# A change to a kernel

A Trainium2 kernel in Tile. Each change is traced through the code before it is run; then its result is given, and at the end why.

## The reference

~~~python
import jax, jax.numpy as jnp
from jax import lax
import numpy as np
D_MODEL = 1024
BATCH = 1
SEQ = 1024
DEPTH = 2
N_MIXERS = 2
HEAD_DIM = 64
N_Q_HEADS = D_MODEL // HEAD_DIM
N_KV_HEADS = N_Q_HEADS // 4
GROUP = N_Q_HEADS // N_KV_HEADS
Q_DIM = N_Q_HEADS * HEAD_DIM
KV_DIM = N_KV_HEADS * HEAD_DIM
QKV_DIM = Q_DIM + 2 * KV_DIM
WINDOW = 128
BLOCK = 128
ROT_DIM = HEAD_DIM // 4
ROPE_THETA = 500000.0
NEG_INF = -1e30
HGRN_DK = 128
HGRN_HEADS = D_MODEL // HGRN_DK
HGRN_DV = D_MODEL // HGRN_HEADS
CHUNK = 64
D_FF = 4 * D_MODEL
NORM_EPS = 1e-5
N_ATTN_LAYERS = (DEPTH + N_MIXERS - 1) // N_MIXERS
N_HGRN_LAYERS = DEPTH // N_MIXERS
kernel_name = "hybrid_swa_sink_hgrn2_sqrelu"
def rmsnorm(x, gain):
    xf = x.astype(jnp.float32)
    y = xf * lax.rsqrt(jnp.mean(jnp.square(xf), axis=-1, keepdims=True) + NORM_EPS)
    return (y * gain.astype(jnp.float32)).astype(x.dtype)
def rotary_tables(positions):
    inv_freq = ROPE_THETA ** (-jnp.arange(0, ROT_DIM, 2, dtype=jnp.float32) / ROT_DIM)
    ang = positions.astype(jnp.float32)[..., None] * inv_freq
    return jnp.cos(ang), jnp.sin(ang)
def apply_partial_rotary(x, cos, sin):
    half = ROT_DIM // 2
    cos = cos.astype(x.dtype)
    sin = sin.astype(x.dtype)
    x1 = x[..., :half]
    x2 = x[..., half:ROT_DIM]
    return jnp.concatenate([x1 * cos - x2 * sin, x2 * cos + x1 * sin, x[..., ROT_DIM:]], axis=-1)
def sliding_window_attention(h, positions, w_qkv, b_qkv, sinks, w_o):
    bsz, seq, _ = h.shape
    nb = seq // BLOCK
    qkv = h @ w_qkv + b_qkv
    q = qkv[..., :Q_DIM].reshape(bsz, seq, N_KV_HEADS, GROUP, HEAD_DIM)
    k = qkv[..., Q_DIM:Q_DIM + KV_DIM].reshape(bsz, seq, N_KV_HEADS, HEAD_DIM)
    v = qkv[..., Q_DIM + KV_DIM:].reshape(bsz, seq, N_KV_HEADS, HEAD_DIM)
    cos, sin = rotary_tables(positions)
    q = apply_partial_rotary(q, cos[:, :, None, None, :], sin[:, :, None, None, :])
    k = apply_partial_rotary(k, cos[:, :, None, :], sin[:, :, None, :])
    qb = q.reshape(bsz, nb, BLOCK, N_KV_HEADS, GROUP, HEAD_DIM)
    def band(t):
        tp = jnp.pad(t, ((0, 0), (BLOCK, 0), (0, 0), (0, 0)))
        tp = tp.reshape(bsz, nb + 1, BLOCK, N_KV_HEADS, HEAD_DIM)
        return jnp.concatenate([tp[:, :-1], tp[:, 1:]], axis=2)
    kb = band(k)
    vb = band(v)
    scores = jnp.einsum('bnqkgd,bnskd->bnkgqs', qb, kb).astype(jnp.float32) * (HEAD_DIM ** -0.5)
    qi = jnp.arange(BLOCK)[:, None]
    kj = jnp.arange(2 * BLOCK)[None, :]
    delta = qi + BLOCK - kj
    key_pos = jnp.arange(nb)[:, None, None] * BLOCK + kj[None] - BLOCK
    mask = (delta >= 0) & (delta < WINDOW) & (key_pos >= 0)
    scores = jnp.where(mask[None, :, None, None], scores, NEG_INF)
    sink = sinks.astype(jnp.float32).reshape(1, 1, N_KV_HEADS, GROUP, 1, 1)
    m = jnp.maximum(jnp.max(scores, axis=-1, keepdims=True), sink)
    e = jnp.exp(scores - m)
    probs = e / (jnp.sum(e, axis=-1, keepdims=True) + jnp.exp(sink - m))
    out = jnp.einsum('bnkgqs,bnskd->bnqkgd', probs.astype(vb.dtype), vb)
    return out.reshape(bsz, seq, Q_DIM) @ w_o
def hgrn2_recurrence(h, lower_bound, w_in, g_norm, w_o):
    bsz, seq, _ = h.shape
    nc = seq // CHUNK
    q, f, i, g = jnp.split(h @ w_in, 4, axis=-1)
    q = jax.nn.silu(q.astype(jnp.float32))
    lb = lower_bound.astype(jnp.float32)
    forget = lb + (1.0 - lb) * jax.nn.sigmoid(f.astype(jnp.float32))
    k = 1.0 - forget
    log_f = jnp.log(forget)
    def to_chunks(t, d):
        return t.reshape(bsz, nc, CHUNK, HGRN_HEADS, d).transpose(1, 0, 3, 2, 4)
    xs = (to_chunks(q, HGRN_DK), to_chunks(k, HGRN_DK),
          to_chunks(i.astype(jnp.float32), HGRN_DV), to_chunks(log_f, HGRN_DK))
    causal = jnp.tril(jnp.ones((CHUNK, CHUNK), dtype=bool))
    def chunk_step(state, inp):
        qc, kc, vc, lc = inp
        b = jnp.cumsum(lc, axis=2)
        o_inter = jnp.einsum('bhtd,bhde->bhte', qc * jnp.exp(b), state)
        diff = b[:, :, :, None, :] - b[:, :, None, :, :]
        decay = jnp.exp(jnp.where(causal[None, None, :, :, None], diff, -jnp.inf))
        scores = jnp.einsum('bhtd,bhtsd,bhsd->bhts', qc, decay, kc)
        o_intra = jnp.einsum('bhts,bhse->bhte', scores, vc)
        b_last = b[:, :, -1]
        new_state = jnp.exp(b_last)[..., None] * state + jnp.einsum(
            'bhsd,bhse->bhde', kc * jnp.exp(b_last[:, :, None, :] - b), vc)
        return new_state, o_inter + o_intra
    state0 = jnp.zeros((bsz, HGRN_HEADS, HGRN_DK, HGRN_DV), jnp.float32)
    _, o = lax.scan(chunk_step, state0, xs)
    o = o.transpose(1, 0, 3, 2, 4).reshape(bsz, seq, HGRN_HEADS * HGRN_DV)
    o = rmsnorm(o, g_norm) * jax.nn.silu(g.astype(jnp.float32))
    return o.astype(h.dtype) @ w_o
def sqrelu_mlp(h, w_up, w_down):
    return jnp.square(jax.nn.relu(h @ w_up)) @ w_down
def setup_inputs(seed: int = 0) -> dict:
    key = jax.random.key(seed)
    ks = jax.random.split(key, 16)
    f32 = jnp.float32
    def nrm(k, shape, scale):
        return jax.random.normal(k, shape, f32) * scale
    x = jax.random.normal(ks[0], (BATCH, SEQ, D_MODEL), f32)
    positions = jnp.broadcast_to(jnp.arange(SEQ, dtype=jnp.int32)[None, :], (BATCH, SEQ))
    return {
        "x": x,
        "positions": positions,
        "mix_norm": 1.0 + nrm(ks[1], (DEPTH, D_MODEL), 0.02),
        "mlp_norm": 1.0 + nrm(ks[2], (DEPTH, D_MODEL), 0.02),
        "final_norm": 1.0 + nrm(ks[3], (D_MODEL,), 0.02),
        "attn_w_qkv": nrm(ks[4], (N_ATTN_LAYERS, D_MODEL, QKV_DIM), D_MODEL ** -0.5),
        "attn_b_qkv": nrm(ks[5], (N_ATTN_LAYERS, QKV_DIM), 0.02),
        "attn_sinks": nrm(ks[6], (N_ATTN_LAYERS, N_Q_HEADS), 0.5),
        "attn_w_o": nrm(ks[7], (N_ATTN_LAYERS, Q_DIM, D_MODEL), Q_DIM ** -0.5),
        "hgrn_w_in": nrm(ks[8], (N_HGRN_LAYERS, D_MODEL, 4 * D_MODEL), D_MODEL ** -0.5),
        "hgrn_g_norm": 1.0 + nrm(ks[9], (N_HGRN_LAYERS, HGRN_HEADS * HGRN_DV), 0.02),
        "hgrn_w_o": nrm(ks[10], (N_HGRN_LAYERS, HGRN_HEADS * HGRN_DV, D_MODEL), D_MODEL ** -0.5),
        "hgrn_lower_bounds": nrm(ks[11], (DEPTH, HGRN_HEADS * HGRN_DK), 0.1),
        "mlp_w_up": nrm(ks[12], (DEPTH, D_MODEL, D_FF), D_MODEL ** -0.5),
        "mlp_w_down": nrm(ks[13], (DEPTH, D_FF, D_MODEL), D_FF ** -0.5),
    }
def reference(x, positions, mix_norm, mlp_norm, final_norm, attn_w_qkv, attn_b_qkv, attn_sinks,
              attn_w_o, hgrn_w_in, hgrn_g_norm, hgrn_w_o, hgrn_lower_bounds, mlp_w_up, mlp_w_down):
    lbs = jnp.cumsum(jax.nn.softmax(hgrn_lower_bounds.astype(jnp.float32), axis=0), axis=0)
    lbs = lbs - lbs[0:1]
    for layer in range(DEPTH):
        j = layer // N_MIXERS
        h = rmsnorm(x, mix_norm[layer])
        if layer % N_MIXERS == 0:
            y = sliding_window_attention(h, positions, attn_w_qkv[j], attn_b_qkv[j],
                                         attn_sinks[j], attn_w_o[j])
        else:
            y = hgrn2_recurrence(h, lbs[layer], hgrn_w_in[j], hgrn_g_norm[j], hgrn_w_o[j])
        x = x + y.astype(x.dtype)
        h = rmsnorm(x, mlp_norm[layer])
        x = x + sqrelu_mlp(h, mlp_w_up[layer], mlp_w_down[layer]).astype(x.dtype)
    return rmsnorm(x, final_norm)
_drawn_inputs = setup_inputs
def setup_inputs(seed=0):
    import zlib
    import numpy as np
    out = dict(_drawn_inputs(seed))
    spreads = {}
    factors = {'mix_norm': 4.24,
     'final_norm': 8.943,
     'attn_sinks': 37.87,
     'hgrn_g_norm': 22.663,
     'hgrn_lower_bounds': 8.0,
     'mlp_norm': 5.717}
    for name, (base, spread) in spreads.items():
        noise = np.random.default_rng([zlib.crc32(name.encode()), seed]).standard_normal(out[name].shape)
        drawn = base * np.exp(spread * noise) if base else spread * noise
        out[name] = __import__('jax').numpy.asarray(drawn.astype(out[name].dtype))
    for name, factor in factors.items():
        out[name] = (out[name] * factor).astype(out[name].dtype)
    return out
~~~

## The kernel

This version passes the check below. Parts that the changes do not touch are left out, as marked.

~~~python
# ... lines 1 to 4 stand in the diff
import concourse.tile as tile
from concourse import mybir
from concourse.masks import make_identity
F32 = mybir.dt.float32
F32R = mybir.dt.float32r
I32 = mybir.dt.int32
AF = mybir.ActivationFunctionType
ALU = mybir.AluOpType
AX = mybir.AxisListType
P = 128
T = 1024
D = 1024
KT = D // P
NH = 2
TH = T // NH
FF = 4096
MT = FF // P
EPS = 1e-5
N_PAR = 6 * KT
NHQ = 16
NG = 4
HD = 64
ROT = 16
NBLK = T // P
BPH = NBLK // NH
NEG = -1e30
INV_FREQ = [float(v) for v in np.float32(500000.0) ** (-np.arange(0, ROT, 2, dtype=np.float32) / np.float32(ROT))]
MAGIC = 12582912.0
TWO_PI = (6.28125, 2029.0 / 2**20, 2 * np.pi - 6.28125 - 2029.0 / 2**20)
PI_DOWN = float(np.float32(3.1415925))
BUFS = {"a": 60, "t": 18, "m": 6, "sm": 8, "wr": 6, "wh": 5, "wl": 5, "p": 4, "q": 4}
CH = 64
QB = 32
LEVELS = 5
NCH = 16
HOMES = "aaaaaaaaaaaa"
K_SPANS = ((-1, 3), (2, 6), (5, 8))
class View:
    def __init__(self, buf, steps=(), part=None):
        self.buf, self.steps, self.part = buf, steps, part
    def _then(self, *step):
        return View(self.buf, self.steps + (step,), self.part)
    def only(self, *parts):
        return View(self.buf, self.steps, parts)
    def __getitem__(self, key):
        return self._then("__getitem__", (key,), {})
    def bitcast(self, dt):
        return self._then("bitcast", (dt,), {})
    def unsqueeze(self, axis):
        return self._then("unsqueeze", (axis,), {})
    def to_broadcast(self, shape):
        return self._then("to_broadcast", (shape,), {})
    def rearrange(self, pattern, **kw):
        return self._then("rearrange", (pattern,), kw)
    def place(self):
        ap = self.buf.handle()
        for name, args, kw in self.steps:
            ap = getattr(ap, name)(*args, **kw)
        return ap
class Buf:
    def __init__(self, pool, bufs, shape, dtype, tag, name):
        self.pool, self.bufs, self.shape, self.dtype, self.tag, self.name = pool, bufs, shape, dtype, tag, name
        self.tile = None
        self.writer, self.readers = {}, {}
        self.uses, self.users = 0, []
        self.freed, self.previous, self.read = 0.0, None, {}
    def keys(self, part):
        return set(self.writer) | set(self.readers) if part is None else {*part, None}
    def conflicts(self, part, writes):
        for k in self.keys(part):
            if k in self.writer:
                yield self.writer[k]
            if writes:
                yield from self.readers.get(k, ())
# ... lines 79 to 123 left out
FIRSTS = 2, 2
ORDER, AHEAD, HELD = (1, 5, 2, 6, 3, 7, 4), 2, (3, 7, 4)
class Schedule:
# ... lines 127 to 138 left out
        op.rank, op.after, op.first = (at - lead, len(self.ops)), [], []
        before, bufs = set(), {}
# ... lines 141 to 150 left out
        op.bufs, op.before = list(bufs), list(before)
# ... lines 152 to 161 left out
    def forward(self):
# ... lines 163 to 197 left out
        while True:
# ... lines 199 to 219 left out
            left, op = [], None
            while r and op is None:
# ... lines 222 to 224 left out
                if len(o.ways) > 1 and better_elsewhere(o, e, t):
                    left.append((rank, o))
                else:
                    op = o
            for x in left:
# ... lines 230 to 267 left out
    def backward(self, done):
        end = max(op.end for op in done)
        place, heaps, free_at = {}, {e: [] for e in ENGINES}, dict.fromkeys(ENGINES, end)
        for k, op in enumerate(done):
# ... lines 272 to 329 left out
class Net:
# ... lines 331 to 355 left out
        for _ in range(n):
# ... lines 357 to 415 left out
    def ts(self, e, out, x, s1, s2, op0, op1=None, n=TH, psum=False):
        cost = 68 + n * (1.04 if psum else 0.52) if e == "DVE" else 176 + n * 3.33
        cost += 60 * (isinstance(s1, View) and e == "DVE")
        rest = () if op1 is None else (op1,)
        self.op(e, self.engine(e).tensor_scalar, [out], [x, s1, s2], cost, out, x, s1, s2, op0, *rest)
# ... lines 421 to 436 left out
    def weight_split(self, z, first=0, engines=("ACT",), parts=False):
        hi, lo = (self.tile(tag, BUFS[tag], (P, TH), F32R) for tag in ("wh", "wl"))
        c, n = slice(first, TH), TH - first
        if parts:
            for i, part in enumerate(PAIR):
# ... lines 442 to 477 left out
    def token_rstd(self, acc, inner=1.0, outer=1.0, n=TH, keep=False, more=(), busy=(0, 0)):
# ... lines 479 to 481 left out
        for i, z in enumerate(parts):
# ... lines 483 to 516 left out
    def scaled(self, which, hf):
        h = []
        for kt in range(KT):
            x, gain = self.x[kt][hf], self.gain(which, kt)
            hi, lo = self.a(F32R), self.a(F32R)
            if which == hf == kt == 0:
                for i, c in enumerate(PAIR):
# ... lines 524 to 532 left out
        return h, r
    def square_relu(self, m, hf, c, psum):
        r = c
        if psum:
            r = self.t()
            self.act(r, c, AF.Relu)
            self.stt(r, c, 0.0, r, ALU.max, ALU.mult)
        else:
            on_dve = self.call(self.nc.vector.scalar_tensor_tensor, c, c, 0.0, c, ALU.max, ALU.mult)[0]
            steps = [self.call(self.nc.scalar.activation, c, c, func)[0] for func in (AF.Relu, AF.Square)]
            def on_act():
                for step in steps:
                    step()
            self.s.add({"ACT": (on_act, 2 * (94 + TH * 0.834) + 150)}, [c], [c])
        self.hid[m, hf] = self.keep(r)
    def gained(self, which, kt, hf, sign=1.0):
        u, k = self.t(), which * KT + kt
        self.act(u, self.x[kt][hf], AF.Copy, scale=self.gain(which, kt) if sign > 0 else self.minus[:, k : k + 1])
        return u
    def weigh(self, hf):
        y = self.token_rstd(self.sum_squares([self.x[kt][hf] for kt in range(KT)]))
        self.tt("DVE", self.square[hf], y, y, ALU.mult, 4)
        self.spill(hf)
    def begin(self, which):
        self.b, self.u = {k: [] for k in range(1, 8)}, []
        for kt in range(KT):
            sign = 1.0 if kt < HK else -1.0
            u = self.gained(which, kt, 0, sign)
            self.b[1 + kt // HK].append(self.split(u, sign=sign))
            self.u.append(self.keep(u))
            yield
    def finish(self, which, upper_first=False, keep=False):
        x, t, n01, q11 = self.b, [], [], []
        self.u3, self.u5 = [], []
        def lower():
            for j in range(HK):
                n01.append(self.gained(which, j, 1, -1.0))
                z = self.t()
                self.dma(z, self.u[j], 4 * P * TH)
                t.append(z)
                self.tt("any", z, z, n01[j], ALU.add)
                x[5].append(self.split(z, sign=-1.0))
                if keep:
                    self.u5.append(self.keep(z))
        def upper():
            for j in range(HK):
                q11.append(self.gained(which, j + HK, 1))
                x[3].append(self.split(q11[j]))
                if keep:
                    self.u3.append(self.keep(q11[j]))
        def add(z, y):
            if keep:
                self.dma_add(z, y)
            else:
                if not isinstance(y, View) or y.buf.tag[0] == "d":
                    d, y = y, self.t()
                    self.dma(y, d, 4 * P * TH)
                self.tt("any", z, z, y, ALU.add)
        for part in (upper, lower) if upper_first else (lower, upper):
            part()
        for j in range(HK):
            self.tt("any", t[j], q11[j], t[j], ALU.add)
            x[6].append(self.split(t[j]))
        for j in range(HK):
            add(n01[j], q11[j])
            x[7].append(self.split(n01[j]))
        self.u4 = []
        for j in range(HK):
            add(t[j], self.u[j + HK])
            x[4].append(self.split(t[j], sign=-1.0))
            if keep:
                self.u4.append(self.keep(t[j]))
        return x
# ... lines 606 to 618 stand in the diff
        for j in range(HK):
            c = slice(j * P, j * P + P)
            self.mm3(ps, (w[0][:, c], w[1][:, c]), x[j], start and j == 0, j == HK - 1, n, **more)
    def strassen_weights(self, first, second, done=(), inner=()):
        self.s.lead = LEAD
        a = {(i, k): self.raw(src[:, k * TH : k * TH + TH]) for i, src in enumerate((first, second)) for k in range(2)}
        s1, s2, s3, s4 = (self.t(tag="m") for _ in range(4))
        self.tt("any", s1, a[1, 0], a[1, 1], ALU.add)
        self.tt("any", s2, s1, a[0, 0], ALU.subtract)
        self.tt("any", s3, a[0, 0], a[1, 0], ALU.subtract)
        self.tt("any", s4, a[0, 1], s2, ALU.subtract)
        order = [(1, a[0, 0]), (5, s1), (2, a[0, 1]), (6, s2), (3, s4), (7, s3), (4, a[1, 1])]
        order = [(name, z) for name, z in order if name not in done]
        own = {2: a[0, 1], 3: s4, 5: s1}
        for leaf, rows, names, places in inner:
            if rows:
                up, low = (z if isinstance(z, View) else own[z] if isinstance(z, int) else self.raw(z) for z in rows)
                upper, lower = self.t(tag="m"), self.t(tag="m")
                L, R = slice(0, 2 * P), slice(2 * P, TH)
                self.tt("any", upper[:, L], low[:, L], low[:, R], ALU.add, 2 * P)
                self.tt("any", upper[:, R], upper[:, L], up[:, L], ALU.subtract, 2 * P)
                self.tt("any", lower[:, L], up[:, L], low[:, L], ALU.subtract, 2 * P)
                self.tt("any", lower[:, R], up[:, R], upper[:, R], ALU.subtract, 2 * P)
                self.rows[leaf] = {"12": up, "56": upper, "73": lower, "4": low}
            for name, place in zip(names, places):
                order.insert(place, ((leaf, name), self.rows[leaf][name]))
        self.fourth, self.fifth = s4, s1
        w = {name: self.weight_split(z, 2 * P * (isinstance(name, tuple) and name[1] == "4")) for name, z in order}
        self.s.lead = 0
        return w
    def inner_operands(self, own, kept, homes, stream=False, sign=-1.0):
        u = []
        for j in range(HK):
            z = self.t()
            self.dma(z, kept[j], 4 * P * TH)
            u.append(z)
        L, R = slice(0, 2 * P), slice(2 * P, TH)
        part = lambda x, c, k: tuple(z[:, c].only(k) for z in x)
        x, t = {1: [part(own[j], L, "L") for j in range(2)]}, [self.t() for _ in range(2)]
        x[2], x[3] = ([tuple(z[:, c] for z in own[j]) for j in range(2, HK)] for c in (L, R))
        new = self.t if stream else lambda dt: self.t(dt, tag=next(homes))
        def split(name, z):
            y = self.split(z, new if homes else self.t, sign)
            x[name] = [tuple(v[:, c] for v in y) for c in (L, R)] if homes and not stream else self.put_by(y)
        def each(z, f):
            for j, c in enumerate((L, R)):
                f(z[:, c], j)
        each(t[0], lambda z, j: self.tt("any", z, u[j][:, R], u[j][:, L], ALU.subtract, 2 * P))
        if not homes:
            for name, parts in list(x.items()):
                x[name] = [self.tile(f"d{self.n}", 1, (P, TH), F32, self.dram) for _ in range(2)]
                for d, halves in zip(x[name], zip(*parts)):
                    for c, z in zip((L, R), halves):
                        self.dma(d[:, c].only(c.start), z.bitcast(F32), 4 * P * 2 * P)
            split(5, t[0])
        else:
            x[5] = []
        for j, c in enumerate((L, R) if homes else ()):
            hi, lo = part(own[j], R, "R")
            if sign > 0:
                self.copy(hi, t[0][:, c], 2 * P, psum=False)
                self.tt("any", lo, t[0][:, c], hi.bitcast(F32), ALU.subtract, 2 * P)
            else:
                self.act(hi, t[0][:, c], AF.Copy, 2 * P, scale=sign)
                self.stt(lo, t[0][:, c], sign, hi.bitcast(F32), ALU.mult, ALU.subtract, 2 * P)
            x[5].append((hi, lo))
        each(t[0], lambda z, j: self.tt("any", z, u[j + 2][:, R], z, ALU.subtract, 2 * P))
        split(6, t[0])
        each(t[0], lambda z, j: self.tt("any", z, u[j + 2][:, L], z, ALU.subtract, 2 * P))
        split(4, t[0])
        each(t[1], lambda z, j: self.tt("any", z, u[j + 2][:, R], u[j][:, R], ALU.subtract, 2 * P))
        split(7, t[1])
        return x
    def inner_products(self, leaf, w, x, sums, steps, fresh=()):
        main, side = (self.psum()[:, : 2 * P] for _ in range(2))
        L, R = slice(0, 2 * P), slice(2 * P, TH)
        of = {1: (main, "12", 0, True, (0, L)), 2: (side, "12", 2 * P, True, (0, L)), 6: (main, "56", 2 * P, False, (0, R)),
              5: (side, "56", 0, True, (1, R)), 7: (main, "73", 0, False, (1, R)), 3: (side, "73", 2 * P, False, (0, R)),
# ... lines 697 to 718 left out
    def pair_first(self, m):
        self.s.lead = LEAD
        up = self.io["up"][self.layer, m]
# ... lines 722 to 730 left out
    def pair(self, m, x, leaves):
        up, half = self.io["up"][self.layer], MT // 2
        last, odd = m == half - 1, m % 2
        inner, four = [], ("12", "56", "73", "4")
        if leaves and odd and m >= FIRSTS[self.layer]:
# ... lines 736 to 741 left out
        elif leaves and m > INNER[self.layer] + 1:
            inner.append((4, (up[m - 2 + half][:, TH:], up[m - 1 + half][:, TH:]), four, (1, 3, 5, 7)))
            inner.append((3, (), four[2:], (2, 5)))
        w = self.strassen_weights(up[m], up[m + half], ((1, 2) if m < FIRSTS[self.layer] else ()) + ((2, 3, 4, 5) if leaves else ()), inner)
# ... lines 746 to 754 left out
        def between(k):
            for z in now[k]:
                next(z)
        begun = m < FIRSTS[self.layer]
        main = self.first[m] if begun else self.psum("q")
        side = self.psum() if m < FIRSTS[self.layer] - 2 else self.psum("q")
        now = [()] * 4
        if leaves:
# ... lines 763 to 769 left out
            elif m > INNER[self.layer] + 1:
                z4, z3 = leaf(4, ((1, 2), (6, 5), (7, 3), (4,))), self.rest
# ... lines 772 to 777 left out
            self.product(own, w[2], x[2], True)
            self.tt("DVE", u1, own, u1, ALU.add)
            self.square_relu(m, 0, u1, False)
        between(0)
        if not leaves:
            self.product(side, w[5], x[5], True)
            p5 = read(side)
        elif odd:
            early, p5 = (self.t() for _ in range(2))
            run(self.inner_products(5, w, self.quarters[5], [early, p5], ((1, 2), (6, 5), (7, 3), (4,)), (1, 6, 5, 4)))
            u = self.sums[3][-1][1]
            self.tt("DVE", u, u, early, ALU.add)
            upper_right(early, *self.sums[5][-1])
        between(1)
        self.product(main, w[6], x[6], False)
        u2 = read(main)
        if leaves:
            self.sums[3].append((m, u2))
            if odd:
                self.tt("DVE", u2, u2, p5, ALU.add)
                z3 = self.rest = leaf(3, ((1, 2), (6, 5), (7, 3), (4,)))
                next(z3)
        else:
            self.product(side, w[3], x[3], False)
            self.tt("DVE", u2, side, u2, ALU.add)
            self.square_relu(m, 1, u2, False)
        between(2)
        if leaves and last:
            u3 = self.t()
            z4 = self.inner_products(4, w, self.quarters[4], [self.sums[4][-1][1], u3], ((1, 2), (6,), (5, 7), (3, 4)))
            next(z4)
        self.product(main, w[7], x[7], False)
        if leaves and last:
            next(z4)
            self.copy(u3, main)
        else:
            u3 = read(main)
        between(3)
        if leaves and odd:
            next(z3)
        if odd or not leaves:
            upper_right(p5, m + half, u3)
        else:
            self.sums[5].append((m + half, u3))
        if not leaves:
            self.product(main, w[4], x[4], False)
            self.square_relu(m + half, 0, main, True)
            return
        if odd and not begun:
            for n, u in self.sums[2][-2:]:
                self.square_relu(n, 0, u, False)
        elif m > INNER[self.layer] + 1:
            for n, u in self.sums[3][-3:-1]:
                self.square_relu(n, 1, u, False)
            for n, u in self.sums[4][-2:]:
                self.square_relu(n, 0, u, False)
        self.sums[4].append((m + half, u3))
        if last:
            next(z4)
            next(z3)
            next(z4)
            next(z3)
            for n, u in self.sums[3][-2:]:
                self.square_relu(n, 1, u, False)
            for n, u in self.sums[4][-2:]:
                self.square_relu(n, 0, u, False)
    def mlp(self, cut):
        x = self.mlp_second()
        for m in range(MT // 2):
            if m == INNER[self.layer]:
                homes = iter(HOMES)
                self.quarters = {2: self.inner_operands(self.b[2], self.u[HK:], homes),
                                 3: self.inner_operands(self.b[3], self.u3, None, sign=1.0),
                                 4: self.inner_operands(self.b[4], self.u4, homes),
# ... lines 852 to 858 stand in the diff
    def hidden(self, i, hf, p):
        z = self.t()
        self.dma(z, self.hid[p + i * MT // 2, hf], 4 * P * TH)
        return z
    def operands(self, name, p, T, S, held=False):
        a = lambda i, k: self.raw(self.io["down"][self.layer, k, p, :, i])
        h = lambda i, hf: self.hidden(i, hf, p)
        def sum_of(tile, x, y, alu=ALU.subtract):
            self.tt("any", tile, x, y, alu)
            return tile
        if name == 1:
            self.corner = a(0, 0), h(0, 0)
            w, x = self.corner
        elif name == 5:
            first, q00 = self.corner
            T[p] = x = sum_of(self.a(), h(0, 1), q00)
            w = self.t(tag="m")
            self.dma_sum(w, *(self.io["down"][self.layer, k, p, :, 1] for k in range(2)))
        elif name == 6:
            T[p] = x = sum_of(T[p], h(1, 1), T[p])
            w = S[p]
        elif name == 7:
            x = sum_of(self.t(), h(1, 1), h(0, 1))
            w = sum_of(self.t(tag="m"), a(0, 0), a(1, 0))
        elif name == 4:
            x = sum_of(T[p], h(1, 0), T[p])
            w = a(1, 1)
        elif name == 2:
            w, x = a(0, 1), h(1, 0)
            S[p] = sum_of(S[p], w, S[p])
        else:
            w, x = S[p], h(1, 1)
        got = self.split(w) if held else self.weight_split(w), self.split(x)
        if name == 5:
            S[p] = sum_of(self.a(), w, first)
        return got
    def down(self, cut):
        n, ahead = MT // 2, 2
        T, S, y = {}, {}, {}
        main = [self.psum("q") for _ in range(HK)]
        side = [self.psum() for m in range(HK)]
        def products(names, ps, ws, start, stop, tokens=slice(0, TH), ms=range(HK)):
            for p in ps:
                for name in names:
                    (wh, wl), (xh, xl) = ws[name, p]
                    for m in ms:
                        out = (main if name in (1, 6, 7, 4) else side)[m][:, tokens]
                        c = slice(m * P, m * P + P)
                        more = {"skip_group_check": True} if name in (6, 7, 4) or not start else {}
                        first = p == 0 and not more
                        self.mm3(out, (wh[:, c], wl[:, c]), (xh[:, tokens], xl[:, tokens]), first, p == stop,
                                 tokens.stop - tokens.start, **more)
        def run_pass(names, held=0, kept=()):
            ws, todo = {}, list(range(n))
            for p in range(n):
                while todo and todo[0] <= p + ahead or (todo and todo[0] >= n - held and p >= n - held - 1):
                    q = todo.pop(0)
                    for name in names:
                        ws[name, q] = self.operands(name, q, T, S, q >= n - held or (name, q) in kept)
                if p < n - held:
                    products([name for name in names if (name, p) not in kept], [p], ws, True, n - held - 1)
            return ws
        def scaled_sum(hf, out, z, tokens=slice(0, TH)):
            k = tokens.stop - tokens.start
            u = self.t(tag="m")[:, :k]
            self.tt("DVE", u, z, self.r[hf][:, tokens], ALU.mult, k)
            part = out[:, tokens].only(tokens.start)
            self.tt("any", part, u, part, ALU.add, k)
        def residual(m, hf):
            z = self.a()
            self.dma(z, self.x[m][hf], 4 * P * TH)
            return z
        ws = run_pass((1, 5), kept=[(5, n - 1)])
        for m in range(HK):
# ... lines 933 to 939 left out
        for m in range(HK):
            y[1, 1, m] = self.a()
            self.copy(y[1, 1, m], side[m])
        self.r = [self.a() for _ in range(NH)]
        for hf in range(NH):
            self.copy(self.r[hf], self.spread(self.square[hf], r=side[hf]))
# ... lines 946 to 960 left out
        for m in range(HK):
            self.copy(parts[m], side[m])
# ... lines 963 to 972 left out
        if not cut:
# ... lines 974 to 976 left out
            for m in range(HK):
                products((3,), range(n - held, n), ws, False, n - 1, ms=[m])
                scaled_sum(1, self.x[m][1], side[m])
# ... lines 980 to 984 left out
        for tokens in PAIR:
            for m in range(HK):
                products((3,), range(n - held, n), ws, False, n - 1, tokens, [m])
                scaled_sum(1, self.x[m][1], side[m][:, tokens], tokens)
            yield 1, tokens
    def rope_tables(self):
# ... lines 991 to 998 left out
        for i, f in enumerate(INV_FREQ):
# ... lines 1000 to 1061 left out
    def channels(self, ps, r, bias, tables=None):
# ... lines 1063 to 1071 left out
        for i, (a, b) in enumerate(((up, low), (low, up))):
# ... lines 1073 to 1080 left out
    def keys(self, hf, ps, r, tables):
        q = P // 4
        first = [(slice(i * q, i * q + q), d) for i, d in enumerate((0, ROT, ROT // 2, 3 * ROT // 2))]
# ... lines 1084 to 1088 left out
        for i, (first, end) in enumerate(K_SPANS):
# ... lines 1090 to 1099 left out
    def rows_out(self, d, heads, parts, pieces, hf=None):
        for s, z in enumerate(parts):
# ... lines 1102 to 1127 left out
    def first_loads(self):
# ... lines 1129 to 1133 left out
        for kt in range(KT):
# ... lines 1135 to 1140 left out
            else:
                for i, c in enumerate(PAIR):
# ... lines 1143 to 1145 left out
    def qkv(self, hf, h, r, ahead=()):
        W = NG * HD
        shares, tables = [self.a() for _ in range(2)], None
        for cg in range(3):
            if cg == 0:
                kp, vp = ([self.psum() for _ in range(2)] for _ in range(2))
            else:
                qp = [self.psum() for _ in range(4)]
            for kt in range(KT):
                self.s.lead = LEAD
                c = kt % 2 * TH
                known = cg == 0 and kt < len(ahead)
                raw = ahead[kt] if known else self.raw(self.io["wqkv"][cg, kt // 2][:, c : c + TH])
                start = kt == cg == hf == 0
                w = self.weight_split(raw, engines=("DVE", "ACT") if start else ("ACT",), parts=start)
                self.s.lead = 0
                hh, hl = h[kt]
                first, last = kt == 0, kt == KT - 1
                for b in range(BPH if cg == 0 else 0):
                    tok = slice(b * P, b * P + P)
                    hi = hh[:, tok].only(b // 2) if start else hh[:, tok]
                    self.mm3(vp[b // 2][:, b % 2 * W : b % 2 * W + W], (hi, hl[:, tok]), tuple(z[:, :W].only(0) if start else z[:, :W] for z in w), first and b % 2 == 0,
                             last, W, skip_group_check=True)
                sides = w if cg else [z[:, W:] for z in w]
                for m, ps in enumerate(qp if cg else kp):
                    self.mm3(ps, tuple(z[:, m * P : m * P + P] for z in sides), (hh, hl), first, last)
                yield
            if cg == 0:
                total = self.spread(r)
                for z, scale in zip(shares, (1.0, HD**-0.5)):
                    self.act(z, total, AF.Copy, scale=scale)
                self.keys(hf, kp, shares[0], self.table(hf, True))
                for b in range(BPH):
                    self.value(hf * BPH + b, vp[b // 2][:, b % 2 * W : b % 2 * W + W], r[:, b : b + 1])
                tables = self.table(hf, False)
            else:
                for m, ps in enumerate(qp):
                    self.queries(hf, cg - 1, m, ps, shares[1], tables)
# ... lines 1184 to 1194 left out
    def attend(self, hf, out):
        blocks = range(hf * BPH, hf * BPH + BPH)
        for gp in range(NG // 2):
            stacks = [[self.a(F32R) for _ in range(4)] for _ in range(2)]
            for k, z in enumerate(sum(stacks, [])):
                self.dma(z.bitcast(F32), self.dq[hf, gp][k * P : k * P + P], 4 * P * TH, late=1000.0)
            for e in range(2):
                g = 2 * gp + e
                for j in range(2):
                    out[g, j] = self.a()
                sign = 1.0 if hf == gp else -1.0
                for n in blocks[::4]:
                    parts = []
                    for b in range(n, n + 4):
                        parts.append(self.attend_block(g, b, stacks[e]))
                        yield
                    self.values(g, n, parts, out, sign)
    def values(self, g, n, parts, out, sign):
        both = [y for block in parts for y, v in block]
        po = [self.psum("q").rearrange("p (h s) -> p h s", h=2) for _ in range(2)]
        for b, block in enumerate(parts):
            for k, (y, v) in enumerate(block):
# ... lines 1217 to 1222 left out
    def attend_block(self, g, n, stacks):
# ... lines 1224 to 1234 left out
        for jj, ps in enumerate(scores):
# ... lines 1236 to 1279 left out
    def o_proj(self, out, b):
# ... lines 1281 to 1296 left out
                for m in range(HK):
                    c = slice(m * P, m * P + P)
                    self.mm3(bank[m], (w[0][:, c], w[1][:, c]), x[name][p], start and p == 0, p == HK - 1, **more)
                yield
        def residual(m, hf):
            z = self.a()
            self.dma(z, self.io["x"][hf, m], 4 * P * TH)
            return z
        yield from product(1, main, True)
        for m in range(HK):
            z = self.a()
            self.copy(z, main[m])
            p1.append(z)
        yield from product(2, main, False)
        for m in range(HK):
            z = self.x[m][0] = residual(m, 0)
            self.tt("DVE", z, main[m], z, ALU.add)
            self.copy(main[m], p1[m], psum=False)
        n01 = [out[1][p // 2, p % 2] for p in range(HK)]
        t = b00
        for p in range(HK):
            self.dma_add(t[p], n01[p])
            x[5].append(self.split(t[p]))
        yield from product(5, main, False)
        for m in range(HK):
            z = p1[m]
            self.tt("DVE", z, main[m], z, ALU.subtract)
            p5.append(z)
        yield
        b11 = [out[1][2 + p // 2, p % 2] for p in range(HK)]
        for p in range(HK):
            if p < HK // 2:
                self.dma_add(t[p], b11[p])
            else:
                self.tt("DVE", t[p], t[p], b11[p], ALU.add)
            x[6].append(self.split(t[p], sign=-1.0))
            x[3].append(self.split(b11[p]))
        for p in range(HK):
            self.dma_add(t[p], n10[p])
            x[4].append(self.split(t[p]))
            self.dma_add(b11[p], n01[p])
            x[7].append(self.split(b11[p]))
        side = [self.psum("q") for _ in range(HK)]
        yield from product(3, side, True)
        yield from product(6, main, False)
        for m in range(HK):
            z = self.a()
            self.copy(z, main[m])
            self.dma_add(z, self.io["x"][1, m])
            later.append(z)
        for m in range(HK):
            self.x[m][1] = later[m]
            self.tt("DVE", later[m], side[m], later[m], ALU.add)
        later = []
        yield from product(7, main, False)
        for m in range(HK):
            z = self.a()
            self.tt("DVE", z, p5[m], main[m], ALU.subtract)
            self.dma_add(z, self.io["x"][0, m + HK])
            later.append(z)
        for m in range(HK):
            z = self.x[m + HK][1] = residual(m + HK, 1)
            self.tt("DVE", z, z, main[m], ALU.subtract)
        yield from product(4, side, True)
        for m in range(HK):
            z = self.x[m + HK][0] = later[m]
            self.tt("DVE", z, z, side[m], ALU.subtract)
        yield
    def attention(self, layer):
        self.v, self.dv, self.ks, self.kl = [], [], [None] * 3, [None] * 3
        out = [{}, {}]
        ahead = self.first_loads()
        h = [self.scaled(layer, 0)]
        self.attention_constants()
# ... lines 1371 to 1382 stand in the diff
                next(first)
        run(proj)
        run(first)
    def hgrn_constants(self):
        bounds = self.const((P, 2 * KT))
        self.dma(bounds, self.io["lb"], 4 * P * 2 * KT)
        l0, l1 = (bounds[:, i * KT : i * KT + KT] for i in range(2))
        top, e0, e1, lb = (self.const((P, KT)) for _ in range(4))
        self.tt("DVE", top, l0, l1, ALU.max, KT)
        for e, l in ((e0, l0), (e1, l1)):
            self.tt("DVE", e, l, top, ALU.subtract, KT)
            self.act(e, e, AF.Exp, KT)
        self.tt("DVE", lb, e0, e1, ALU.add, KT)
        self.op("DVE", self.nc.vector.reciprocal, [lb], [lb], 100, lb, lb)
        self.tt("DVE", e0, e0, lb, ALU.mult, KT)
        self.tt("DVE", e1, e1, lb, ALU.mult, KT)
        self.tt("DVE", lb, e0, e1, ALU.add, KT)
        self.tt("DVE", lb, lb, e0, ALU.subtract, KT)
        self.f_mul, self.f_add = self.const((P, KT)), self.const((P, KT))
        self.ts("DVE", self.f_mul, lb, -0.5, 0.5, ALU.mult, ALU.add, KT)
        self.tt("DVE", self.f_add, self.f_mul, lb, ALU.add, KT)
        nc = self.nc
        si, ti, bits = (self.t(I32, (P, QB)) for _ in range(3))
        self.op("Pool", nc.gpsimd.iota, [si], [], 300, si, pattern=[[0, QB]], base=0, channel_multiplier=1)
        self.op("Pool", nc.gpsimd.iota, [ti], [], 300, ti, pattern=[[1, QB]], base=0, channel_multiplier=0)
        self.ts("DVE", si, si, QB - 1, None, ALU.bitwise_and, None, QB)
        self.tt("DVE", bits, si, ti, ALU.bitwise_xor, QB)
        self.diag = self.const((P, QB))
        self.ts("DVE", self.diag, bits, 0, None, ALU.is_equal, None, QB)
        self.level_mask = []
        for lg in range(LEVELS):
            mask, later = self.const((P, QB), I32), self.t(I32, (P, QB))
            self.ts("DVE", mask, bits, lg, None, ALU.logical_shift_right, None, QB)
            self.ts("DVE", mask, mask, 1, None, ALU.is_equal, None, QB)
            self.ts("DVE", later, ti, 1 << lg, None, ALU.bitwise_and, None, QB)
            self.ts("DVE", later, later, 0, None, ALU.is_gt, None, QB)
            self.tt("DVE", mask, mask, later, ALU.mult, QB)
            self.level_mask.append(mask)
    def put_by(self, views):
        return [self.keep(v.bitcast(F32)) for v in views]
    def take_back(self, kept):
        views = [self.a(F32R) for _ in kept]
        for v, k in zip(views, kept):
            self.dma(v.bitcast(F32), k, 4 * P * TH)
        return views
    def fetched(self, operands):
        return [self.take_back(z) if isinstance(z, list) else z for z in operands]
    def two_first(self, which, e, x):
        self.s.lead = LEAD
        w = [self.weight_split(self.raw(self.io["win"][which[0], e][:, c : c + TH])) for c in (0, TH)]
        self.s.lead = 0
        main, own, y0 = self.psum(), self.psum(), self.t()
        self.product(main, w[0], x[1], True)
        self.copy(y0, main)
        self.product(own, w[1], x[2], True)
        self.tt("DVE", y0, own, y0, ALU.add)
        return main, y0
    def two(self, which, e, x, out, begun=None):
        w = self.strassen_weights(*(self.io["win"][i, e] for i in which), (1, 2) if begun else ())
        main, y0 = begun or (self.psum(), self.t())
        side, own = self.psum(), begun or self.psum()
        y1, z0, z1 = (self.t() for _ in range(3))
        out += [(y0, y1), (z0, z1)]
        if not begun:
            self.product(main, w[1], x[1], True)
            self.copy(y0, main)
        yield
        self.product(side, w[5], self.fetched(x[5]), True)
        self.copy(z1, side)
        yield
        self.product(main, w[6], x[6], False)
        self.copy(y1, main)
        yield
# ... lines 1456 to 1462 left out
        self.product(side, w[3], self.fetched(x[3]), False)
        self.tt("DVE", y1, side, y1, ALU.add)
# ... lines 1465 to 1472 left out
    def gates(self, e, x, rs, r, out, begun):
        y = []
        yield from self.two((0, 3), e, x, y, begun[0])
        qs, gs = (list(z) for z in y)
        for hf in range(NH):
            for z in (qs[hf], gs[hf]):
# ... lines 1479 to 1483 left out
                else:
                    qs[hf] = [self.t() for _ in range(2)]
                    for i, c in enumerate(PAIR):
# ... lines 1487 to 1489 left out
        yield from self.two((1, 2), e, x, y, begun[1])
# ... lines 1491 to 1505 left out
    def recurrence(self, e, gates, totals, out):
# ... lines 1507 to 1514 left out
        def level(lg, bank, at, qs, ks, late):
            n = NC * QB // 2
            part = bank[:, at * n : at * n + n].rearrange("p (c t) -> p c t", c=NC)
            for hf, (q, k) in enumerate(zip(qs, ks)):
# ... lines 1519 to 1538 left out
        for hf, (q, k) in enumerate(zip(qs, ks)):
# ... lines 1540 to 1554 left out
        for hf, (q, k) in enumerate(zip(q1, k1)):
# ... lines 1556 to 1580 left out
        for hf, (q, k) in enumerate(zip(q5, k5)):
# ... lines 1582 to 1584 left out
        for hf, (q, k) in enumerate(zip(q6, k6)):
# ... lines 1586 to 1592 left out
        for hf in range(NH):
# ... lines 1594 to 1596 left out
            for b in range(2):
                up, down = (slice(b * CH + i * QB, b * CH + i * QB + QB) for i in range(2))
                self.memset(s[down, :, b, :QB].only(f"z{b}"), 0.0, "Pool")
                for i, rows in enumerate((up, down)):
# ... lines 1601 to 1608 left out
        for hf, (q, k) in enumerate(zip(qs, ks)):
# ... lines 1610 to 1662 left out
    def second_double(self, qs, ks, tot, tots, at):
        n, new, out = TH // 4, [], ([], [])
        for hf in range(NH):
            tv, q, k = self.pairs(tot[hf]), self.t(), self.t()
            for i, z in enumerate(qs[hf]):
# ... lines 1668 to 1680 left out
    def double(self, H, qs, ks, tot, tots, at, apart=None):
        n, new, out = TH // (2 * H), [], ([], [])
        for hf in range(NH):
            tv = tot[hf].rearrange("p (n a) -> p n a", a=2)
            for i, z in enumerate((qs[hf], ks[hf])):
# ... lines 1686 to 1742 left out
    def hgrn_out(self, x, totals):
# ... lines 1744 to 1770 left out
        main, side = [self.psum() for _ in range(HK)], [self.psum("q") for _ in range(HK)]
# ... lines 1772 to 1776 left out
        for m in range(HK):
            w, z = ready[2, 0]
            self.mm(side[m], w[0][:, :P], z[0], True, True)
            self.copy(side[m], p1[m], psum=False)
            self.tt("DVE", p5[m], main[m], p1[m], ALU.subtract)
        products(2, side, False)
        for m in range(HK):
            scaled_sum(0, m, side[m])
        yield
        products(6, main, False)
        for m in range(HK):
            self.copy(side[m], main[m])
        products(3, side, False)
        for m in range(HK):
            scaled_sum(1, m, side[m])
        products(7, main, False)
        for m in range(HK):
            self.tt("DVE", side[m], main[m], p5[m], ALU.subtract)
            scaled_sum(1, m + HK, main[m])
        products(4, side, False)
        for m in range(HK):
            scaled_sum(0, m + HK, side[m])
# ... lines 1799 to 1802 left out
    def hgrn_first(self, layer):
        run(self.begin(layer))
        self.rs = [self.token_rstd(self.sum_squares([self.x[kt][0] for kt in range(KT)]), keep=True)]
        self.spill(0)
    def hgrn(self, layer):
        self.hgrn_constants()
        x, r = self.finish(layer, True), [self.a() for _ in range(NH)]
# ... lines 1810 to 1816 left out
        before = iter(())
        for e in range(KT):
            got = []
            interleave(self.gates(e, streamed if e else x, self.rs, r, got, [None] * 2 if e else begun), before, 15, 14)
            before = self.recurrence(e, got, totals, y)
        run(before)
        first = self.mlp_first(layer)
        for _ in self.hgrn_out(y, totals):
            for _ in range(HK):
                next(first)
# ... lines 1827 to 1852 left out
    for _ in pieces:
        pass
def interleave(main, other, n_main, n_other):
    done = 0
    for k, _ in enumerate(main):
        while done * n_main < (k + 1) * n_other and next(other, run) is not run:
            done += 1
    run(other)
def stagger(units, n):
    before = iter(())
    for unit in units:
        for _ in range(n):
            next(before, None)
            next(unit, None)
        run(before)
        before = unit
# ... lines 1869 to 1902 left out
def build(arrays, phases):
    import concourse.bacc as bacc
# ... lines 1905 to 1918 left out
    for hf, _ in net.mlp(False):
# ... lines 1920 to 1924 left out
def kernel(**inputs):
    from concourse.bass_utils import run_bass_kernel_spmd
# ... lines 1927 to 1931 left out
~~~

## The check

Each version is built for the chip and then run in the instruction-level simulator with its race detector on. The run must end, and the outputs must be finite and agree with the reference within bounds. A version can fail by a data race, a semaphore race, a deadlock, NaN or inf, wrong values, a read of memory that it has not written, or a refusal by the build. The simulator fills memory that was never written with NaN and refuses most reads of bytes that still belong to an earlier tile. Tile gives a tile its slot at its first write; tiles of one tag take their slots in the order in which the code first writes them, while other ready work may be reordered; a deadlock over slots is found when the kernel is built. The race detector takes semaphore waits and drains, with what follows from them, as order. Queue order serves between TensorE's matmuls and transposes, except in the row-tile case below; on another engine it does not order a compute instruction's write after an earlier compute instruction's read, whatever the distance. It also counts as data races, when nothing orders them, two engines on one PSUM bank and 32-partition quadrant, reads included; two matmuls from different row tiles of one tiling mode into one bank and quadrant; and two Pool instructions in which different Q7 cores both read or both write the same 16 partitions, the cores being counted from each operand's start partition. A wait on an engine's compute instruction covers its earlier compute instructions. Most reads of SBUF or PSUM bytes last written under another tensor's name are refused, padding included.

## Change 1, to the kernel above

~~~diff
--- before.py
+++ after.py
@@ -1,4 +1,5 @@
 import heapq
+from itertools import chain
 from contextlib import ExitStack
 import numpy as np
 import concourse.bass as bass
@@ -606,13 +607,9 @@
     def mlp_first(self, layer):
         self.layer, self.hid, self.y = layer, {}, {}
         yield from self.begin(2 + layer)
-        if not layer:
-            self.weigh(0)
     def mlp_second(self):
         self.first = [self.pair_first(m) for m in range(FIRSTS[self.layer])]
         x = self.finish(2 + self.layer, keep=True)
-        if not self.layer:
-            self.weigh(1)
         return x
     def product(self, ps, w, x, start, n=TH):
         more = {} if start else {"skip_group_check": True}
@@ -852,7 +849,7 @@
                                  5: self.inner_operands(self.b[5], self.u5, homes, True)}
                 self.sums, self.rows = {2: [], 3: [], 4: [], 5: []}, {}
             self.pair(m, x, m >= INNER[self.layer])
-            if self.layer and m == 1:
+            if m == (2, 1)[self.layer]:
                 self.weigh(0)
                 self.weigh(1)
         yield from self.down(cut)
@@ -1371,12 +1368,17 @@
         run(self.qkv(0, *h[0], ahead))
         self.load_x([1])
         h.append(self.scaled(layer, 1))
-        interleave(self.attend(0, out[0]), self.qkv(1, *h[1]), 16, 24)
+        rest = self.qkv(1, *h[1])
+        for k, _ in enumerate(self.attend(0, out[0])):
+            for _ in range((k + 1) * 18 // 16 - k * 18 // 16):
+                next(rest)
         tiles = [[out[0][2 * k + p // 2, p % 2] for p in range(HK)] for k in range(2)]
         proj, first = self.o_proj(out, tiles), self.mlp_first(layer)
+        side = chain(rest, proj)
+        left = 6 + 13
         for k, _ in enumerate(self.attend(1, out[1])):
-            if k % 4 < 3 or k == 15:
-                next(proj)
+            for _ in range((k + 1) * left // 16 - k * left // 16):
+                next(side)
         for k in range(14):
             next(proj)
             if k % 3 == 2:
~~~

### Trace

**Step 1, the hunks.**
- Import: adds `chain`. No buffer.
- `mlp_first` and `mlp_second`: drop `weigh(0)` and `weigh(1)` for layer 0. Touches `self.square`, the x tiles (tag "a", 60 slots) and their spill.
- `mlp`: `m == (2, 1)[self.layer]` now calls both weighs, at pair 2 in layer 0 and at pair 1 in layer 1.
- `attention`: `interleave(...)` becomes a hand loop of 18 `next(rest)`. The remainder of `qkv(1)` is chained before `o_proj` and drawn 19 times inside `attend(1)`. Touches `dq[1, *]`, `ks`, `dv`, PSUM tags "p" and "q", h tiles.

**Step 2, yield counts.** `attend` runs gp 0..1 and e 0..1, with one n each since `blocks[::4]` of 4 blocks has one entry. Four blocks each give 2*2*4 = 16 yields. `qkv` yields once per `kt` per `cg`: 3*8 = 24, and the tail of cg = 2 runs only on the 25th `next`. In the first loop the running total is (k+1)*18//16: k=0 gives 1, k=7 gives 9, k=15 gives 18. 18 is below 24, so no StopIteration escapes from `next(rest)`. When the for loop asks `attend(0)` a 17th time, the last `values` runs, so `out[0]` is complete before `tiles = ...`. Six yields of `rest` remain, which matches `left = 6 + 13`.

**Step 3, is everything that attend(1) reads emitted by then?** First `next` of `attend(1)` reads `self.dq[1, 0]`, keys and values of half 1. The tail of cg = 0, `self.keys(hf, kp, ...)` and `self.value(...)`, runs on the 9th `next` of `rest`; the tail of cg = 1, `self.queries(hf, cg - 1, m, ps, ...)` with index 0, on the 17th. Both lie inside the 18. The body of `queries` is left out; its second argument is 0 or 1, four m of 128 channels give 512 channels, and `attend` reads 4*P = 512 rows of `dq[hf, gp]`, so index 0 pairs with gp 0.

**Step 4, dq[1, 1].** It is read when `attend(1)` enters gp = 1, on its 9th `next`, after the body of k = 7. Draws by then: 8*19//16 = 9. Draws 1 to 6 take the remaining yields, and draw 7 runs the tail `queries(1, 1, ...)` and goes on to the first yield of `proj`. So gp = 1 is traced two draws after its writer. Had the tail sat at draw 10 the read would have preceded it; here `(k + 1) * left // 16` closes it.

**Step 5, half 0 against half 1 in the straddling key span.** `K_SPANS` entry (2, 6) covers blocks 2..5, so half 1's `keys` writes a buffer that attend(0) reads. The old interleave had drawn 9 from `qkv(1)` after k = 5, the new one has drawn 9 after k = 7. The writer is merely traced later relative to the reads of group 1. Write after read on that buffer goes through `conflicts(part, writes)`, which yields `self.readers` for a write, and Tile places its own semaphores. The half-1 part is read only by attend(1), after draw 9.

**Step 6, does proj meet an `out[1]` entry before it exists?** proj draws after body k are the total minus 6: k=5:1, k=7:3, k=8:4, k=10:7, k=11:8, k=12:9, k=15:13. The old code had 5, 6, 7, 9, 9, 10, 13 there; never fewer. If `product` yields once per p, products 1, 2, 5 plus the bare `yield` make 13. `n01` needs groups 0 and 1, traced by the 9th `next` of `attend(1)`; it is looked up no earlier than k = 12. The 14th draw, which reads groups 2 and 3 as `b11`, comes in `for k in range(14)`, after `attend(1)` has ended. Total draws of proj by the end are 13 as before, so the following loop is unmoved.

**Step 7, PSUM.** `qp` holds four `psum()` tiles over eight yields, all of tag "p" if that is the default, and it already overlapped attend(0); `values` takes "q". In attend(1) `qp` and the o_proj `main` are sequential through `chain`: `main` is made inside a generator body that starts only after the tail of cg = 2 has been traced. Their bank order is therefore qp, then main. The allocation in `attend_block` is left out, but its code is the same for both halves, so it overlaps `qp` in attend(1) as it did in attend(0). Bank × quadrant clashes are kept apart because two live tiles are never in one bank and same-bank accesses are tracked.

**Step 8, slots of "a" in attention.** At the new overlap: h of half 1 takes 16, `out[0]` 8, stacks 8, shares 2, `out[1]` up to 4 in gp 0, so 38 before keys and other residents. attend(0) in gp 1 held 34 of the same. A few more, with the proj splits only after h has ended. A lead flag left set between yields was another concern: `self.s.lead = 0` comes before each `yield`.

**Step 9, weigh: values.** `weigh` reads `self.x[kt][hf]`, writes `self.square[hf]` and spills. Between the old and the new place, `finish` only reads x through `gained`, and pairs 0..2 read x operands and weights, pairs 0 and 1 also `self.first`. First reader of `self.square` is `down`, `self.copy(self.r[hf], self.spread(self.square[hf], ...))`, and `residual` fetches `self.x[m][hf]` there too. `yield from self.down(cut)` follows all 16 pairs, and m = 2 occurs once. Both halves are still weighed exactly once.

**Step 10, weigh: slots.** Is there a deadlock over "a"? Seven operands of four splits, hi and lo, come to 56, if `split` uses "a". With both x halves 72 are asked of 60 until weigh ends. Before, half 1 alone gave 64, also above 60, so the program order of traces cannot be the order in which the operations run. `Buf.tile` starts as `None` and the view is resolved in `place()`, while `Schedule.forward` picks operations from ready heaps; the weigh work can be brought forward. Layer 1 has the 72 with its weighs after pair 1, the same `begin` and `finish`, and the same `FIRSTS`. Layer 0 now differs by one more pair in front. `INNER` and the heap code are left out, so whether pair 2 can hold up the weighs' temporaries is not settled by printed lines; no printed line makes a cycle.

**Step 11, forecast.** Traced orders and values all close. The riskiest new access is `attend(1)`'s read of `dq[1, 1]`, closed by the draw count (nine by k = 7, writer at seven). The remaining risk is the slot pressure of step 10, a possible build deadlock, with no line shown that produces it. A pass is expected.

Verdict before the run: it passes the check (chance of passing: 78 in 100).

### Result

The version passed the check. It also gave the right result on a Trainium2 chip.

## Why change 1 passed

A near version produced NaN or inf:

~~~text
NonfiniteError: d7677_1676 has 65536 nan elements, 100%
~~~

From that version to this one:

~~~diff
--- before.py
+++ after.py
@@ -1371,10 +1371,10 @@
         rest = self.qkv(1, *h[1])
         for k, _ in enumerate(self.attend(0, out[0])):
-            for _ in range((k + 1) * 16 // 16 - k * 16 // 16):
+            for _ in range((k + 1) * 18 // 16 - k * 18 // 16):
                 next(rest)
         tiles = [[out[0][2 * k + p // 2, p % 2] for p in range(HK)] for k in range(2)]
         proj, first = self.o_proj(out, tiles), self.mlp_first(layer)
         side = chain(rest, proj)
-        left = 8 + 13
+        left = 6 + 13
         for k, _ in enumerate(self.attend(1, out[1])):
             for _ in range((k + 1) * left // 16 - k * left // 16):
~~~

The most fragile place is the first `next` of `attend(1, out[1])`, which traces the loads from `self.dq[1, 0]`. By name and index, their writer is `self.queries(hf, cg - 1, m, ps, ...)` at the end of `cg == 1`. `qkv` yields eight times per `cg`, so that tail runs on the 17th `next(rest)`. The line `(k + 1) * 18 // 16 - k * 18 // 16` makes 18 draws before `attend(1)` starts, one to spare.

The near version made 16. Its 17th draw came only after the first body of `attend(1)`, so the loads were recorded before any write of `dq[1, 0]`, and that read had no writer to wait for. The simulator fills unwritten memory with NaN. Its `left = 8 + 13` still traced `dq[1, 1]` in time: ten draws by k=7, with the tail on the ninth. So `dq[1, 0]` alone was early.

The message names only `d7677_1676` with 65536 elements, which is 128 × 512, the size of one of the eight P-row loads that `attend` makes from `dq[hf, gp]`. The printed lines do not show whether that name is `dq[1, 0]` or a tensor downstream. The rule is from the code, that a dependency is built from operations already added (for a read, `conflicts` yields only recorded writers), and from the check's NaN fill. The kernel before the change drew all 24 yields and the tail in `interleave`.

The trace in hindsight. The forecast was right. Step 3 decided it: the `cg == 1` tail falls on the 17th draw and 18 are made. Its draw counts hold on recount, as do the counts of steps 2, 4, 5 and 6. Step 3 is false in "`attend` reads 4*P = 512 rows of `dq[hf, gp]`": `sum(stacks, [])` has eight tiles, as step 8 counts, so `attend` reads 8*P = 1024 rows, and the match of rows does not support the pairing of index 0 with gp 0.

Step 11 is false in "The riskiest new access is `attend(1)`'s read of `dq[1, 1]`": that read has two draws spare (nine against seven), while `dq[1, 0]` has one (18 against 17), and that is the one the near version lost.

Steps 3 and 7 rested on the left-out bodies of `queries` and `attend_block`; steps 8 and 10 assumed where `split` puts its tiles. The pass settles step 10's open doubt: the later `weigh` calls build without a slot deadlock.

To carry over. When a producer generator is drawn by a fixed count instead of to its end, find the exact draw on which each write after a yield runs, and check that it precedes the consumer's first read of each index, the first index included.
